# A change to a kernel

A Trainium2 kernel in raw Bass. Each change is traced through the code before it is run; then its result is given, and at the end why.

## The inputs

From the reference program:

~~~python
D_MODEL = 1024
BATCH = 1
SEQ = 512
DEPTH = 2
N_MIXERS = 2
N_GLA_LAYERS = (DEPTH + 1) // 2
N_SWA_LAYERS = DEPTH // 2
GLA_HEADS = 4
GLA_DK = D_MODEL // 2
GLA_DV = D_MODEL
GLA_HK = GLA_DK // GLA_HEADS
GLA_HV = GLA_DV // GLA_HEADS
GLA_GATE_RANK = 16
GLA_GATE_NORMALIZER = 16.0
GLA_CHUNK = 64
GLA_IN = 2 * GLA_DK + 2 * GLA_DV + GLA_GATE_RANK
SWA_HEAD_DIM = 64
SWA_Q_HEADS = D_MODEL // SWA_HEAD_DIM
SWA_GROUP = 8
SWA_KV_HEADS = SWA_Q_HEADS // SWA_GROUP
SWA_WINDOW = 128
SWA_BLOCK = SWA_WINDOW
SWA_IN = (SWA_Q_HEADS + 2 * SWA_KV_HEADS) * SWA_HEAD_DIM
D_FF = 4 * D_MODEL
NORM_EPS = 1e-6
POOL_WINDOWS = (2, 4, 8, 16)
POOL_GROUP = D_MODEL // 8
POOL_WIDTH = POOL_GROUP * len(POOL_WINDOWS)
SSM_D_INNER = D_MODEL
SSM_HEAD_DIM = 64
SSM_HEADS = SSM_D_INNER // SSM_HEAD_DIM
SSM_GROUPS = 2
SSM_STATE = 128
SSM_CONV = 4
SSM_CHUNK = 128
SSM_CONV_DIM = SSM_D_INNER + 2 * SSM_GROUPS * SSM_STATE
EVEN_IN = POOL_WIDTH + SSM_D_INNER + SSM_CONV_DIM + SSM_HEADS
def setup_inputs(seed=0):
    out = dict(first_inputs(seed))
    for name, value in second_inputs(seed + 1).items():
        if name != "x":
            out[name + "_2"] = value
    return out
def setup_inputs(seed=0):
    import zlib
    import numpy as np
    out = dict(_drawn_inputs(seed))
    spreads = {}
    factors = {'gla_b_gate_up': 8.0,
     'swa_sinks': 7.274,
     'pool_scale_2': 3.714,
     'conv_b_2': 8.0,
     'd_skip_2': 8.0,
     'ssm_norm_w_2': 4.522,
     'q_norm_w_2': 8.0,
     'kv_norm_w_2': 5.023,
     'fgate_b_2': 29.944}
    for name, (base, spread) in spreads.items():
        noise = np.random.default_rng([zlib.crc32(name.encode()), seed]).standard_normal(out[name].shape)
        drawn = base * np.exp(spread * noise) if base else spread * noise
        out[name] = __import__('jax').numpy.asarray(drawn.astype(out[name].dtype))
    for name, factor in factors.items():
        out[name] = (out[name] * factor).astype(out[name].dtype)
    return out
~~~

## The kernel

This version passes the check below. Parts that the changes do not touch are left out, as marked.

~~~python
from contextlib import ExitStack
import numpy as np
import concourse.bass as bass
from concourse import mybir
F32 = mybir.dt.float32
F32R = mybir.dt.float32r
U32 = mybir.dt.uint32
BF16 = mybir.dt.bfloat16
ALU = mybir.AluOpType
ACT = mybir.ActivationFunctionType
AX = mybir.AxisListType.X
P = 128
T = 512
NT = 4
D = 1024
NEG = -1.0e30
ALPHA = 4.0 ** 0.25
NS = 6
# ... lines 19 to 26 stand in the diff
NR_ = 968
def shape_constants():
    i = np.arange(P)
    s, c = i[:, None], i[None, :]
    k = np.zeros((P, NCONST), np.float32)
    k[:, C_ID:C_ID + P] = s == c
    k[:, C_TRIB:C_TRIB + P] = (s <= c) & (s // 64 == c // 64)
# ... lines 34 to 40 stand in the diff
    bands = np.zeros((P, 4, 3, P), np.float32)
    for g, w in enumerate((2, 4, 8, 16)):
        cur = ((s <= c) & (s > c - w)).astype(np.float32)
        bands[:, g, 0] = cur / np.minimum(c + 1, w) - (s == c)
        bands[:, g, 1] = cur / w - (s == c)
        bands[:, g, 2] = (s - P > c - w).astype(np.float32) / w
    half = 16
    f = np.power(np.float32(10000.0), -np.arange(half, dtype=np.float32) / np.float32(half)).astype(np.float32)
    ang = (np.arange(T, dtype=np.float32)[:, None] * f[None, :]).astype(np.float32)
    rope = np.zeros((96, 2 * T + 96), np.float32)
    rope[:64, 0:T] = 1.0
    rope[64:80, 0:T] = rope[80:96, 0:T] = np.cos(ang).T
    rope[64:80, T:2 * T] = rope[80:96, T:2 * T] = np.sin(ang).T
# ... lines 54 to 57 left out
class Queue:
    def __init__(self, sem, link):
        self.sem, self.link = sem, link
        self.ops, self.n, self.seen = [], 0, {}
    def wait(self, *producers):
        for p in producers:
            if p is None:
                continue
            if isinstance(p, list):
                self.wait(*p)
                continue
            sem, value = p
            if self.seen.get(sem.name, 0) < value:
                self.seen[sem.name] = value
                self.ops.append((0, sem, value))
    def do(self, ins, *producers, sig=True, free=False):
        self.wait(*producers)
        if self.link and self.n and not free:
            self.wait((self.sem, self.n))
        if sig:
            self.n += 1
            self.ops.append((1, ins, self.sem, 1))
            return (self.sem, self.n)
        self.ops.append((1, ins, None, 0))
    def dma(self, out, in_, sem, *producers):
        self.wait(*producers)
        self.ops.append((1, lambda e, out=out, in_=in_: e.dma_start(out, in_), sem, 16))
# ... lines 85 to 92 left out
def program(nc, d, out):
    with ExitStack() as ctx:
        base = [(nc.sbuf_base + 31) // 32 * 32]
        end = nc.sbuf_top
        def at(name, off, shape, dt=F32):
            return nc.alloc_sbuf_tensor_at(name, shape, dt, offset=off)
        def sb(name, shape, dt=F32):
            n = int(np.prod(shape[1:])) * 4
            t = at(name, base[0], shape, dt)
            base[0] += (n + 31) // 32 * 32
            return t
        sems = {}
        def sem(name):
            if name not in sems:
                sems[name] = ctx.enter_context(nc.semaphore(name))
# ... lines 108 to 113 stand in the diff
        al_off = base[0]
        AL = sb("AL", [P, 8, T], F32R)
        WS = sb("WS", [P, NS, RW])
        WH = sb("WH", [P, NS, RW], F32R)
        WL = sb("WL", [P, NS, RW], F32R)
        CK = sb("CK", [P, NCONST])
        VC = sb("VC", [P, NV])
        ROWS = sb("ROWS", [P, NR_])
        ST = sb("ST", [P, 256])
        JUNK = sb("JUNK", [P, D])
# ... lines 124 to 129 stand in the diff
        room = end - s_off
        assert room >= 16 * T * 8 + 4096, room
        PS = [ctx.enter_context(nc.psum_tensor(f"PS{i}", [P, 512], F32)) for i in range(8)]
        def region(prefix, off, limit):
            pos = [off]
            def take(name, shape, dt=F32):
                n = int(np.prod(shape[1:])) * 4
                t = at(prefix + name, pos[0], shape, dt)
                pos[0] += (n + 31) // 32 * 32
                assert pos[0] <= limit, (prefix, name, pos[0] - limit)
                return t
            return take
        IDENT = CK[:, C_ID:C_ID + P]
        TRIB = CK[:, C_TRIB:C_TRIB + P]
# ... lines 144 to 150 stand in the diff
        HL = take("HL", [P, 16, T], F32R)
        HT = take("HT", [P, 2, T])
        take = region("g_", s_off, end)
        gQ = take("Q", [P, 4, T])
        gK = take("K", [P, 4, T])
        gKI = take("KI", [P, 4, T])
        gKE = take("KE", [P, NT, 4, P])
        gLA = take("LA", [P, NT, T])
# ... lines 159 to 165 stand in the diff
        take = region("s_", s_off, end)
        sQ = take("Q", [P, 8, T])
        sK = take("K", [P, 2, T])
# ... lines 169 to 171 left out
        take = region("e_", s_off, end)
        eXS = take("XS", [P, NT, D])
# ... lines 174 to 178 left out
        ePL = take("PL", [P, 4, T], F32R)
        eBAND = take("BAND", [P, 12, P])
# ... lines 181 to 186 stand in the diff
        eACC1 = TB[:, :, :].rearrange("p a (b n) -> p (a b) n", b=2)
        eST = JUNK[:, :].rearrange("p (g n) -> p g n", g=2)
        eL = at("e_L", ah_off, [P, 3, NT, P])
        eM = at("e_M", ah_off + 3 * NT * P * 4, [P, 3, NT, P])
        eXE = at("e_XE", al_off, [P, 3, T])
        eTM = at("e_TM", al_off + 3 * T * 4, [P, 2, T])
        take = region("o_", s_off, end)
# ... lines 194 to 197 left out
        oMK = take("MK", [96, 8, T])
        oMV = take("MV", [P, NT, T])
# ... lines 200 to 206 stand in the diff
        qsem = {k: sem("q_" + k) for k in ("pe", "act", "dve", "pool", "sp")}
        wsem = [sem(f"w{i}") for i in range(NS)]
        def emission(stream):
# ... lines 210 to 216 left out
            def load(q, pieces, *producers):
                s = sem(f"ld{nsem[0]}")
                nsem[0] += 1
                for o, i in pieces:
                    q.dma(o, i, s, *producers)
                return (s, 16 * len(pieces))
            def row(ap, n):
                return ap.rearrange("(o n) -> o n", o=1).broadcast_to((P, n))
            bf = [None] * 8
            conv_tok, used = {}, {}
            def wdma(i):
# ... lines 228 to 230 left out
                for c, w, ap in src:
# ... lines 232 to 234 left out
                    sp.dma(dst, ap, wsem[i % NS], conv_tok.get(i - NS))
                wtot[i] = wtot.get(i - NS, 0) + 16 * len(src)
            def prep_act(i):
# ... lines 238 to 241 left out
                conv_tok[i] = [act.do(lambda e: e.activation(WH[:, s, 0:w], WS[:, s, 0:w], ACT.Copy),
                                      (wsem[s], wtot[i]), used.get(i - NS), free=True)]
# ... lines 244 to 252 left out
            def prep(i):
                prep_act(i)
                prep_pool(i)
            wtot = {}
            def gemm_steps(kind, src, nk, xs, banks, ready, mw=P, head=None, on_token=None, finish=None, tail=None):
# ... lines 258 to 262 left out
                def three(i, w, kc, m, sig, cs=slice(0, T)):
# ... lines 264 to 273 left out
                    for j, (lt, r) in enumerate(trio):
                        tok = pe.do(lambda e, o=o, lt=lt, r=r, st=(kc == 0 and j == 0 and cs.start == 0), sp_=(kc == nk - 1 and j == 2):
                                    e.matmul(o, lt, r, start=st, stop=sp_, skip_group_check=head is not None),
                                    sig=(sig and j == 2))
# ... lines 278 to 329 left out
            def run(steps, fills):
                k = 0
                while True:
                    try:
                        next(steps)
                    except StopIteration as stop:
                        return stop.value
                    if k in fills:
                        fills[k]()
                    k += 1
            def gemm(*a, **k):
                steps = gemm_steps(*a, **k)
                while True:
                    try:
                        next(steps)
                    except StopIteration as stop:
                        return stop.value
            def cols(w, c0, n, rows=None):
                def src(kc):
                    return [(0, n, w[kc * P:(kc + 1) * P, c0:c0 + n])]
                return src
            def split(h, l, src, producers, gain=None):
                if gain is None:
                    a = act.do(lambda e: e.activation(h, src, ACT.Copy), *producers, free=True)
                    v = dve.do(lambda e: e.tensor_tensor(l, src, h.bitcast(F32), ALU.subtract), a, *producers, free=True)
                else:
                    a = act.do(lambda e: e.activation(h, src, ACT.Copy, scale=gain), *producers, free=True)
                    v = dve.do(lambda e: e.scalar_tensor_tensor(l, src, gain, h.bitcast(F32), ALU.mult, ALU.subtract),
                               a, *producers, free=True)
                return [a, v]
# ... lines 360 to 378 left out
            AHL = [(AH[:, k, :], AL[:, k, :]) for k in range(8)]
# ... lines 380 to 388 left out
            tki = load(act, [(CK[:, 0:C_PW + 16], d["k_const"][:, 0:C_PW + 16])])
# ... lines 390 to 402 left out
            def vcol(c):
                return VC[:, c:c + 1]
            def feat_half(src, toks, half, banks, gain, ready, free):
                hs = slice(256 * half, 256 * half + 256)
                for j in range(4):
                    b = banks[j]
                    pe.wait(bf[b])
                    for c in range(2):
                        for t in range(2):
                            pe.wait(toks[2 * half + t])
                            tok = pe.do(lambda e, b=b, c=c, t=t, j=j: e.transpose(
                                PS[b][:, (2 * c + t) * P:(2 * c + t + 1) * P], src(2 * half + t, 2 * j + c), IDENT),
                                sig=(c == 1 and t == 1))
# ... lines 416 to 438 left out
            def ms_eps(o, i, *producers):
                return dve.do(lambda e: e.tensor_scalar(o, i, 1.0 / D, 1e-6, ALU.mult, ALU.add), *producers, free=True)
            def norm_in(t, xt):
                return sumsq(X[:, t, :], JUNK[:, :], stc(5, t), xt)
# ... lines 443 to 450 left out
            def first_norm(xt, gain):
                toks = [None] * NT
# ... lines 453 to 463 stand in the diff
                yw = [[None, None] for _ in range(NT)]
                e0, p1, xn, sq, p2, hn = ([None] * NT for _ in range(6))
                tb = [None] * NT
                xn = list(xt)
                def put(t, cg, b, tok):
# ... lines 469 to 474 left out
                    else:
                        q = TB[:, t // 2, (t % 2) * 512:(t % 2) * 512 + 512]
# ... lines 477 to 507 left out
                def on_token(m, tok):
# ... lines 509 to 515 left out
                def finish(tok, preps):
# ... lines 517 to 558 left out
                done = run(gemm_steps("T", wsrc(0), nk, xs, banks, ready), fills)
# ... lines 560 to 628 left out
            def swiglu(layer, ready, mid, xt, last=None):
# ... lines 630 to 634 left out
                for g0, g1 in ((0, 6), (6, 11)):
                    hr = []
                    for g in range(g0, g1):
# ... lines 638 to 642 left out
                        if g == 0:
                            tgb = load(act, [(GB[:, 0, :], row(d["ln_ffn_g_2"][layer], D)),
# ... lines 645 to 665 left out
                    for cg in range(2):
# ... lines 667 to 669 left out
                        for t in range(NT):
                            b = banks[t]
                            o = X[:, t, cg * 512:(cg + 1) * 512]
                            v = dve.do(lambda e, o=o, b=b: e.scalar_tensor_tensor(o, o, ALPHA, PS[b][:, :], ALU.mult,
                                                                                 ALU.add), done[t], ot[t], free=True)
# ... lines 675 to 677 left out
            w = d["gla_w_in"][0]
            gA = nextb()
            gB = nextb()
# ... lines 681 to 686 stand in the diff
            qt, kt, kx, ke, vt = [], [], [], [], []
            for h in range(4):
                v = dve.do(lambda e, h=h: e.tensor_scalar(gQ[:, h, :], PS[gA[h]][:, :], 128.0 ** -0.5, None, ALU.mult),
                           done[h])
                bf[gA[h]] = [v]
                qt.append(v)
# ... lines 693 to 695 left out
            done = gemm("F", rsrc, 8, AHL, [gB[0]], ready)
# ... lines 697 to 714 left out
            done = run(gemm_steps("F", cols(w, 512, 512), 8, AHL, gC, ready),
                       {2: lambda: (gate_in(0), gate_in(1)), 3: lambda: (gate_in(2), gate_in(3)),
                        4: lambda: gate_act(ACT.Abs), 5: lambda: gate_act(ACT.Exp, scale=-1.0),
                        6: lambda: gate_act(ACT.Ln, bias=1.0)})
# ... lines 719 to 754 left out
            done = run(gemm_steps("T", cols(w, 1024, 512), 8, AHL, gA, ready),
                       {3: lambda: decays(0), 4: lambda: decays(1), 6: lambda: decays(2), 7: lambda: decays(3)})
            v_evac(0, gA, done)
            tket = [None] * NT
            def end_keys(t):
                b = gA[t]
                pe.wait(bf[b], ke)
                for h in range(4):
                    tok = pe.do(lambda e, h=h: e.transpose(PS[b][:, h * P:(h + 1) * P], gK[:, h, t * P:(t + 1) * P], IDENT),
                                sig=(h == 3))
# ... lines 765 to 767 left out
            done = run(gemm_steps("T", cols(w, 1536, 512), 8, AHL, gB, ready),
                       {4: lambda: end_keys(0), 5: lambda: end_keys(1), 6: lambda: end_keys(2), 7: lambda: end_keys(3)})
# ... lines 770 to 785 left out
            def state(n):
                t, rs_ = n // 2, slice(64 * (n % 2), 64 * (n % 2) + 64)
                for h in range(4):
# ... lines 789 to 791 left out
                    tok = pe.do(lambda e, h=h, b=b: e.matmul(PS[b][:, (h % 2) * 256:(h % 2) * 256 + 256], gKE[rs_, t, h, :],
                                                             Y[rs_, t, h * 256:(h + 1) * 256], start=True, stop=True),
                                sig=(h % 2 == 1))
# ... lines 795 to 806 left out
            def outputs(t):
                k = t % 2
                for h in range(4):
                    b, oc = ob[h], slice((h % 2) * 256, (h % 2) * 256 + 256)
                    if h % 2 == 0:
                        pe.wait(bf[b])
                    pe.do(lambda e, b=b, oc=oc, h=h: e.matmul(PS[b][:, oc], gAT[:, k, h, :], Y[:, t, h * 256:(h + 1) * 256],
                                                              start=True, stop=False, skip_group_check=True), att[t], vt,
                          sig=False)
                    for cc in range(2):
                        nn = 2 * t + cc
                        if nn > 0:
                            tok = pe.do(lambda e, b=b, oc=oc, h=h, nn=nn, cc=cc: e.matmul(
                                PS[b][64 * cc:64 * cc + 64, oc], gQ[:, h, nn * 64:nn * 64 + 64], gS[:, nn % 2, h, :],
                                start=False, stop=True, skip_group_check=True), sready[nn])
                inter[2 * t] = inter[2 * t + 1] = at_free[k] = tok
            def normed(t):
                tok = (pe.sem, pe.n)
                gn = ROWS[:, R_GN:R_GN + 256]
                for h in range(4):
                    b, oc = ob[h], slice((h % 2) * 256, (h % 2) * 256 + 256)
                    a = act.do(lambda e, b=b, oc=oc, h=h: e.activation(JUNK[:, 0:256], PS[b][:, oc], ACT.Square,
                                                                       accum_out=ST[:, 80 + h:81 + h]), tok)
                r = rstd(ST[:, 84:88], ST[:, 80:84], 4, 1e-6, 1.0 / 256, a, tki)
                for h in range(4):
                    b, oc = ob[h], slice((h % 2) * 256, (h % 2) * 256 + 256)
                    v = dve.do(lambda e, b=b, oc=oc, h=h: e.scalar_tensor_tensor(
                        Y[:, t, h * 256:(h + 1) * 256], PS[b][:, oc], ST[:, 84 + h:85 + h], gn, ALU.mult, ALU.mult), r, tr,
                        free=True)
                    bf[b] = [v]
                od[t] = v
            def chunk_a(t):
                return lambda: (scores(t), state(2 * t))
            def chunk_b(t):
                return lambda: outputs(t)
            def chunk_c(t):
                return lambda: (state(2 * t + 1), normed(t))
            gt = [[None, None] for _ in range(NT)]
            def gated(t, cg, tok):
                o = gG[:, t, cg * 512:(cg + 1) * 512]
                a = act.do(lambda e: e.activation(o, PS[gA[t]][:, :], ACT.Silu), tok, free=True)
                bf[gA[t]] = [a]
                gt[t][cg] = a
# ... lines 850 to 869 stand in the diff
                for i in preps:
# ... lines 871 to 877 stand in the diff
            xt, ready, mid = rms_close(lambda cg: cols(d["gla_w_out"][0], cg * 512, 512), 8, AHL, ready, None, GB[:, 0, :],
                                       tgb, tx, V_MLPPRE, mid=mid)
            xt, ready, mid = mlp_relu2(0, ready, mid, GB[:, 1, :], tgb, xt, V_MIXPRE + 8)
            def attention(groups, SB_, PTB, free):
# ... lines 882 to 884 left out
                before = [(pe.sem, pe.n), (act.sem, act.n), (dve.sem, dve.n)]
# ... lines 886 to 905 left out
                for u in range(n + 6):
# ... lines 907 to 917 left out
                    if 0 <= v < n:
                        G2, hs2 = units[v]
                        k2, b2, nb = v % ns, pbank(), len(hs2) * G2["W"] // P
                        pe.wait(bf[b2], pd[v])
# ... lines 922 to 929 left out
                    if 0 <= w_ < n:
# ... lines 931 to 937 left out
                        for i in range(0, H3, per):
                            c0 = hs3[i] // 2
                            o = PS[ob][64 * par:64 * par + 64, c0 * P:(c0 + per) * P]
                            for kb in range(nk3):
                                tv_ = pe.do(lambda e, o=o, i=i, kb=kb, G3=G3, hs3=hs3, p4=p4, per=per, nk3=nk3: e.matmul(
                                    o.rearrange("p (h n) -> p h n", h=per), G3["v"](hs3[i], kb), p4[:, i:i + per, kb, :],
                                    start=(kb == 0), stop=(kb == nk3 - 1), skip_group_check=True),
                                    sig=(i + per == H3 and kb == nk3 - 1))
# ... lines 946 to 1041 left out
            def ksrc(kc):
                r = slice(kc * P, (kc + 1) * P)
                return [(64 * j, 64, w[r, 1024 + 64 * (j // 2):1088 + 64 * (j // 2)]) for j in range(4)]
# ... lines 1045 to 1058 left out
            def swa_group(t, kv):
                W = P if t == 0 else 2 * P
# ... lines 1061 to 1079 left out
            hdone = (pe.sem, pe.n)
            jfree = (act.sem, act.n)
            te = load(act, [(eBAND[:, :, :].rearrange("p a b -> p (a b)"), d["k_band"]),
                            (ePW[:, :, :], d["pool_w_2"][0].rearrange("g c d -> c g d"))], hdone)
            def log1p_exp_neg_abs(z, t1, u, dd, ln):
                a = act.do(lambda e: e.activation(t1, z, ACT.Abs), (dve.sem, dve.n))
# ... lines 1086 to 1102 left out
            for t in range(NT):
                v = dve.do(lambda e, t=t, b=bA[t]: e.tensor_copy(U[:, t, :], PS[b][:, :]), done[t], (act.sem, act.n))
# ... lines 1105 to 1109 left out
            def conv(g, banks, done):
                sums_ = [None] * 4
                def taps(m):
                    c, b = 4 * g + m, banks[m]
                    acc = eCV[:, m, :]
                    v = act.do(lambda e: e.activation(acc, PS[b][:, :], ACT.Identity, bias=vcol(V_CB + c),
                                                      scale=vcol(V_CW + 36 + c)), done[m], cvf[m], tvc, free=True)
# ... lines 1117 to 1145 left out
            done = run(gemm_steps("F", dsrc, 8, AHL, [bA[0]], ready), {0: c2[0], 4: c2[1]})
            tdt = dve.do(lambda e: e.tensor_copy(eAT[:, :], PS[bA[0]][0:16, :]), done[0], free=True)
            bf[bA[0]] = [tdt]
            D_ = {}
# ... lines 1150 to 1164 left out
            def b_tokens():
                D_["bt"] = []
                for g in range(2):
                    b = bB[1 + g]
                    pe.wait(bf[b], cva[8 + g])
                    for t in range(NT):
                        tok = pe.do(lambda e, g=g, t=t, b=b: e.transpose(PS[b][:, t * P:(t + 1) * P],
                                                                         eBC[:, g, t * P:(t + 1) * P], IDENT),
                                    sig=(t == 3))
# ... lines 1174 to 1177 left out
            def sums():
                b = bB[3]
                pe.wait(bf[b], D_["da"])
# ... lines 1181 to 1186 left out
                D_["acs"] = v
                v = dve.do(lambda e: e.tensor_tensor(DTf[4], PS[b][:, 64:128], DTf[2], ALU.subtract), v)
                v2 = dve.do(lambda e: e.tensor_copy(DTf[5], PS[b][:, 64:128]), v)
                bf[b] = [v2]
                D_["na"] = dve.do(lambda e: e.tensor_scalar(DTf[6], DTf[2], -1.0, None, ALU.mult), v2)
                act.do(lambda e: e.activation(DTf[3], DTf[2], ACT.Exp), v)
                act.do(lambda e: e.activation(DTf[4], DTf[4], ACT.Exp), v)
                D_["e"] = act.do(lambda e: e.activation(DTf[5], DTf[5], ACT.Exp), v2)
                D_["dd"] = dve.do(lambda e: e.tensor_tensor(DTf[4], DTf[4], DTf[0], ALU.mult), D_["e"])
            def acs_rows():
                b = bB[0]
                pe.wait(bf[b], D_["acs"])
# ... lines 1199 to 1205 stand in the diff
            c0 = conv(0, b0, done)
            done = run(gemm_steps("F", cols(w, 2048, 512), 8, AHL, bB, ready),
# ... lines 1208 to 1211 left out
            def z_cols(cg, banks, fills):
                done = run(gemm_steps("T", cols(w, 512 + cg * 512, 512), 8, AHL, banks, ready), fills)
                for t in range(NT):
                    zt[t][cg] = act.do(lambda e, t=t, b=banks[t]: e.activation(Y[:, t, cg * 512:(cg + 1) * 512],
                                                                              PS[b][:, :], ACT.Silu), done[t], xt,
# ... lines 1217 to 1303 left out
            def combine(g, ytok):
                gs = slice(g * T, (g + 1) * T)
                def add(t):
# ... lines 1307 to 1336 left out
            tok_df = (pe.sem, pe.n)
            pooled = (pe.sem, pe.n)
# ... lines 1339 to 1349 left out
            for u in range(18):
                for f, t in work.get(u, []):
                    f(t, u // 8)
# ... lines 1353 to 1360 stand in the diff
                        ld[u] = act.do(lambda e, t=t, u=u, b=b, k=k: e.activation(
                            eL[:, k, t, :], PS[b][:, t * P:(t + 1) * P], ACT.Exp, bias=DT[6][:, t, u:u + 1]), tok,
                            D_["na"], free_a, md[u - 3] if u > 2 else None, free=True)
                    bf[b] = [ld[u]]
                    for t in range(NT):
                        md[u] = dve.do(lambda e, t=t, u=u, k=k, g=g: e.scalar_tensor_tensor(
                            eM[:, k, t, :], eL[:, k, t, :], DT[0][:, t, u:u + 1], eCB[:, g, t, :], ALU.mult, ALU.mult), ld[u],
                            D_["cb%d" % g], yd[u - 3] if u > 2 else None, free=True)
                v = u - 2
                if v >= 0:
                    k = v % 3
                    pe.wait(md[v], xst[v // 8])
                    for t in range(NT):
                        if v % 8 == 0:
                            pe.wait(bf[bB[t]])
                        yd[v] = pe.do(lambda e, t=t, v=v, k=k: e.matmul(
                            PS[bB[t]][:, (v % 8) * 64:(v % 8) * 64 + 64], eM[:, k, t, :], eXS[:, t, v * 64:v * 64 + 64],
# ... lines 1378 to 1391 stand in the diff
            xt, ready, mid = swiglu(0, ready, mid, xt)
            w = d["odd_w_in_2"][0]
            hdone = (pe.sem, pe.n)
            tro = load(act, [(oROPE[:, :], d["k_rope"])], hdone)
            b1 = nextb()
            b2 = nextb()
# ... lines 1398 to 1400 left out
            done = gemm("T", lsrc, 8, AHL, b1, ready, head=mid)
# ... lines 1402 to 1406 left out
            F = [oF[:, j, :].rearrange("p (t e) -> p t e", t=NT) for j in range(4)]
# ... lines 1408 to 1417 left out
            v = pool.do(lambda e: e.memset(TB[:, 0, 0:384], 0.0), (act.sem, act.n))
            tk4 = pool.do(lambda e: e.tensor_copy(kr4[:, :, 64:96], Y[:, :, 768:800]), v, lt)
            R_ = {}
# ... lines 1421 to 1429 left out
            def gate_sums():
                b = b1[0]
                pe.wait(bf[b], tlf)
                for t in range(NT):
                    for s in range(t + 1):
                        tok = pe.do(lambda e, t=t, s=s: e.matmul(PS[b][:, t * 8:t * 8 + 8], TRI if s == t else ONES,
                                                                 F[0][:, s, :], start=(s == 0), stop=(s == t)),
                                    sig=(t == 3 and s == 3))
                R_["f"] = dve.do(lambda e: e.tensor_copy(oF[:, 1, :], PS[b][:, 0:32]), tok)
                bf[b] = [R_["f"]]
            def gate_rows():
                b = b1[1]
                pe.wait(bf[b], R_["f"])
# ... lines 1443 to 1449 stand in the diff
                pe.wait(bf[b], tk4)
                for t in range(NT):
                    tok = pe.do(lambda e, t=t: e.transpose(PS[b][0:96, t * P:(t + 1) * P], TB[:, 0, t * 96:(t + 1) * 96],
                                                           IDENT), sig=(t == 3))
                R_["k0"] = dve.do(lambda e: e.tensor_copy(KR, PS[b][0:96, :]), tok, (act.sem, act.n))
                bf[b] = [R_["k0"]]
            def key_rotated():
                R_["k"] = rotate(KR, b1[3], 0, R_["k0"])
            done = run(gemm_steps("T", cols(w, 1544, 512), 8, AHL, b2, ready),
                       {3: key_rows, 5: key_rotated, 6: gate_sums, 7: gate_rows})
            for t in range(NT):
                v = dve.do(lambda e, t=t: e.tensor_copy(Y[:, t, 0:512], PS[b2[t]][:, :]), done[t], xt, free=True)
# ... lines 1462 to 1477 left out
            for m in range(4):
                v = dve.do(lambda e, m=m: e.tensor_scalar(oQ[:, m, :], PS[b1[m]][:, :], 0.125, None, ALU.mult), done[m],
                           free=True)
                bf[b1[m]] = [v]
                qt.append(v)
            done = gemm("F", cols(w, 512, 512), 8, AHL, b2, ready)
            for m in range(4):
                v = act.do(lambda e, m=m: e.activation(oK[:, m, :], PS[b2[m]][:, :], ACT.Copy), done[m], free=True)
                bf[b2[m]] = [v]
                kt.append(v)
            ltok = {}
            def lat_rows(c, b):
                pe.wait(bf[b], nt_)
# ... lines 1491 to 1535 stand in the diff
            for g in range(2):
                bk = (b1, b2)[g]
                done = run(gemm_steps("F", cols(wq, g * 384, 384), 4, AHL[0:4], bk, ready[0:4], mw=96),
                           {k: lambda k=k: query_rotated(k) for k in range(4)} if g else {})
                free_a = done
                for m in range(4):
                    v = act.do(lambda e, h=4 * g + m, b=bk[m]: e.activation(oMQ[:, h, :], PS[b][0:96, :], ACT.Copy,
                                                                            scale=96.0 ** -0.5), done[m], free=True)
                    bf[bk[m]] = [v]
                    mq0.append(v)
# ... lines 1546 to 1553 stand in the diff
                if h % 2:
                    query_rotated(4 + h // 2)
            def causal_group(fox, t):
                W = (t + 1) * P
                def score(o, h):
                    rs_ = slice(64 * (h % 2), 64 * (h % 2) + 64)
                    if fox:
                        pe.do(lambda e: e.matmul(o, oQ[rs_, h // 2, t * P:W], oK[rs_, h // 2, 0:W], start=True, stop=False,
                                                 skip_group_check=True), qt, kt, sig=False)
                    else:
                        pe.do(lambda e: e.matmul(o, oMQ[:, h, t * P:W], oMK[:, h, 0:W], start=True, stop=False,
                                                 skip_group_check=True), mq, mk, sig=False)
                def place(o, src, h, after):
                    return dve.do(lambda e: e.scalar_tensor_tensor(o, src, F[1][:, t, h:h + 1], oNF[:, h, 0:W], ALU.add,
                                                                   ALU.add), fg, after, free=True)
                vv = oV if fox else oMV
                c = 0 if fox else 512
                return dict(t=t, c=c // P, W=W, mw=P, units=head_units(W), score=score, place=place if fox else None, sink=None,
                            v=lambda h, kb: vv[:, kb, h * 64:h * 64 + 64], out=Y[:, t, c:c + 512], ofree=ofree,
                            hold=fox, shared=False)
            ofree = (pe.sem, pe.n)
# ... lines 1575 to 1584 stand in the diff
            return found, dict(tensor=pe, scalar=act, vector=dve, gpsimd=pool, sync=sp)
        found, _ = emission([])
        found, queues = emission(found)
# ... lines 1588 to 1625 left out
~~~

## The check

Each version is built for the chip and then run in the instruction-level simulator with its race detector on. The run must end, and the outputs must be finite and agree with the reference within bounds. A version can fail by a data race, a semaphore race, a deadlock, NaN or inf, wrong values, a read of memory that it has not written, or a refusal by the build. The simulator fills memory that was never written with NaN and refuses most reads of bytes that still belong to an earlier tile. The race detector takes semaphore waits and drains, with what follows from them, as order. Queue order serves between TensorE's matmuls and transposes, except in the row-tile case below; on another engine it does not order a compute instruction's write after an earlier compute instruction's read, whatever the distance. It also counts as data races, when nothing orders them, two engines on one PSUM bank and 32-partition quadrant, reads included; two matmuls from different row tiles of one tiling mode into one bank and quadrant; and two Pool instructions in which different Q7 cores both read or both write the same 16 partitions, the cores being counted from each operand's start partition. A wait on an engine's compute instruction covers its earlier compute instructions. Most reads of SBUF or PSUM bytes last written under another tensor's name are refused, padding included.

## Change 1, to the kernel above

~~~diff
--- before.py
+++ after.py
@@ -19,8 +19,8 @@
 HEAD = 6
 TAIL = 6
 RW = 512
-C_ID, C_PW, C_TRIB, C_TRI, C_ONE, C_NEGM, C_NEGC, C_SWA = 0, 128, 144, 272, 400, 528, 656, 784
-NCONST = 1040
+C_ID, C_PW, C_TRIB, C_TRI, C_ONE, C_NEGM, C_SWA = 0, 128, 144, 272, 400, 528, 656
+NCONST = 912
 V_MIXPRE, V_MLPPRE, V_BQ, V_BK, V_PSC, V_CW, V_CB, V_SN, V_QN, V_KN = 0, 16, 32, 40, 42, 46, 94, 106, 114, 118
 NV = 120
 R_BG, R_GN, R_BV, R_SINK, R_DTB, R_ALOG, R_DSK, R_FB = 0, 512, 768, 896, 912, 928, 944, 960
@@ -34,7 +34,6 @@
     k[:, C_TRI:C_TRI + P] = s <= c
     k[:, C_ONE:C_ONE + P] = 1.0
     k[:, C_NEGM:C_NEGM + P] = np.where(s <= c, 0.0, NEG)
-    k[:, C_NEGC:C_NEGC + P] = np.where(c <= s, 0.0, NEG)
     j = np.arange(2 * P)[None, :]
     k[:, C_SWA:C_SWA + 2 * P] = np.where((j > s) & (j <= s + P), 0.0, NEG)
     k[:, C_PW:C_PW + 16] = -0.5
@@ -108,6 +107,7 @@
             return sems[name]
         X = sb("X", [P, NT, D])
         Y = sb("Y", [P, NT, D])
+        tb_off = base[0]
         TB = sb("TB", [P, 2, D])
         ah_off = base[0]
         AH = sb("AH", [P, 8, T], F32R)
@@ -124,6 +124,7 @@
         SM = sb("SM", [P, 3, 4, 8])
         NSINK = sb("NSINK", [P, 16])
         MB = sb("MB", [P, 7 * P], BF16)
+        PAIR = sb("PAIR", [48, 16], F32R)
         gb_off = base[0]
         GB = sb("GB", [P, 3, D])
         s_off = base[0]
@@ -144,7 +145,6 @@
         TRI = CK[:, C_TRI:C_TRI + P]
         ONES = CK[:, C_ONE:C_ONE + P]
         NEGM = CK[:, C_NEGM:C_NEGM + P]
-        NEGC = CK[:, C_NEGC:C_NEGC + P]
         SWAM = CK[:, C_SWA:C_SWA + 2 * P]
         take = region("h_", s_off, end)
         HH = take("HH", [P, 16, T], F32R)
@@ -159,7 +159,6 @@
         gG = take("G", [P, NT, D])
         gS = take("S", [P, 2, 4, 256])
         gAT = take("AT", [P, 2, 4, P])
-        gGLR = take("GLR", [P, NT, 16])
         gGLT = JUNK[0:16, T:2 * T]
         gWG = take("WG", [16, T])
         gBL = take("BL", [P, 2, 4, 8])
@@ -181,6 +180,7 @@
         ePW = take("PW", [P, 4, P])
         eDT = take("DT", [P, 10, 64])
         eAT = take("AT", [16, T])
+        eAR = take("AR", [48, T], F32R)
         take = region("eg_", gb_off, s_off)
         eACC0 = take("ACC0", [P, NT, T])
         eDF = take("DF", [P, 2, T])
@@ -200,7 +200,7 @@
         oROPE = take("ROPE", [96, 2 * T + 96])
         oF = take("F", [P, 4, 32])
         oNF = at("o_NF", ah_off, [P, 8, T])
-        oFT = TB[0:8, 1, T:2 * T]
+        oFR = at("o_FR", tb_off + (D + T) * 4, [48, T], F32R)
         take = region("og_", gb_off, s_off)
         oS = take("S", [P, 4, 512])
         oPT = take("PT", [P, 2, 512])
@@ -453,11 +453,13 @@
                 def tile(t):
                     toks[t] = norm_out(t, norm_mid(t, norm_in(t, xt[t])))
                 tile(0), tile(1)
-                for i in range(NS):
+                for i in range(4):
                     prep(i)
                 ready = [[None, None] for _ in range(8)]
                 banks = nextb()
                 drain(feat_half(y_tile, toks, 0, banks, gain, ready, None))
+                for i in range(4, NS):
+                    prep(i)
                 tile(2), tile(3)
                 return ready, lambda: drain(feat_half(y_tile, toks, 1, banks, gain, ready, None))
             def rms_close(wsrc, nk, xs, ready, other, w_row, wtok, xt, gain, free=None, mid=None):
@@ -681,6 +683,8 @@
             done = gemm("F", cols(w, 0, 512), 8, AHL, gA, ready, head=mid)
             act.do(lambda e: e.activation(MB[:, 0:2 * P], SWAM, ACT.Copy), tk)
             tmb = act.do(lambda e: e.activation(MB[:, 2 * P:3 * P], IDENT, ACT.Copy), tki)
+            tpair = dve.do(lambda e: e.tensor_tensor(PAIR[:, :], CK[0:48, C_ID:C_ID + 16], CK[0:48, C_ID + 32:C_ID + 48],
+                                                     ALU.add), tki)
             tns = dve.do(lambda e: e.tensor_scalar(NSINK[:, :], ROWS[:, R_SINK:R_SINK + 16], -1.0, None, ALU.mult), tr)
             tgb = load(act, [(GB[:, 0, :], row(d["ln_mix_post"][0], D)), (GB[:, 1, :], row(d["ln_mlp_post"][0], D))])
             tz = pool.do(lambda e: e.memset(gAT[:, :, :, :], 0.0))
@@ -850,20 +854,22 @@
             def product(t, cg):
                 o, y = gG[:, t, cg * 512:(cg + 1) * 512], Y[:, t, cg * 512:(cg + 1) * 512]
                 gt[t][cg] = dve.do(lambda e: e.tensor_tensor(o, o, y, ALU.mult), gt[t][cg], od[t], free=True)
-            done = run(gemm_steps("T", cols(w, 2048, 512), 8, AHL, gA, ready),
-                       {0: chunk_a(0), 1: chunk_b(0), 2: chunk_c(0), 4: chunk_a(1), 5: chunk_b(1), 6: chunk_c(1)})
-            for t in range(NT):
-                gated(t, 0, done[t])
+            def first_done(tok, preps):
+                gated(3, 0, tok)
+                for i in preps:
+                    prep(i)
+            run(gemm_steps("T", cols(w, 2048, 512), 8, AHL, gA, ready, on_token=lambda m, tok: gated(m, 0, tok),
+                           finish=first_done, tail=1),
+                {0: chunk_a(0), 1: chunk_b(0), 2: chunk_c(0), 4: chunk_a(1), 5: chunk_b(1), 6: chunk_c(1)})
             fr = [[None, None] for _ in range(8)]
             def g_tile(t, kc):
                 return gG[:, t, kc * P:(kc + 1) * P]
             gD = [gB[1], gB[2], gB[0], gB[3]]
             def on_token(m, tok):
-                if m == 0:
-                    for t in range(NT):
-                        product(t, 0)
                 gated(m, 1, tok)
                 product(m, 1)
+                if m == 1:
+                    product(2, 0), product(3, 0)
             def finish(tok, preps):
                 gated(3, 1, tok)
                 product(3, 1)
@@ -871,7 +877,8 @@
                     prep(i)
                 drain(feat_half(g_tile, gt, 0, gD, None, fr, [tok]))
             run(gemm_steps("T", cols(w, 2560, 512), 8, AHL, gA, ready, on_token=on_token, finish=finish, tail=2),
-                {0: chunk_a(2), 1: chunk_b(2), 2: chunk_c(2), 4: chunk_a(3), 5: lambda: (outputs(3), normed(3))})
+                {0: chunk_a(2), 1: chunk_b(2), 2: chunk_c(2), 3: lambda: (product(0, 0), product(1, 0)), 4: chunk_a(3),
+                 5: lambda: (outputs(3), normed(3))})
             ready = fr
             mid = lambda: drain(feat_half(g_tile, gt, 1, gD, None, fr, None))
             bset[0] = 0 if gA is BA else 1
@@ -1199,7 +1206,10 @@
                 for t in range(NT):
                     tok = pe.do(lambda e, t=t: e.transpose(PS[b][0:16, t * P:(t + 1) * P], DT[2][:, t, :], IDENT),
                                 sig=(t == 3))
-                D_["at"] = dve.do(lambda e: e.tensor_copy(eAT[:, :], PS[b][0:16, :]), tok)
+                act.do(lambda e: e.activation(eAR[0:32, :], CK[0:32, 0:T], ACT.Copy, scale=0.0), tok, free=True)
+                h = act.do(lambda e: e.activation(eAR[0:16, :], PS[b][0:16, :], ACT.Copy), tok)
+                D_["at"] = dve.do(lambda e: e.tensor_tensor(eAR[32:48, :], PS[b][0:16, :], eAR[0:16, :].bitcast(F32),
+                                                            ALU.subtract), h)
                 bf[b] = [D_["at"]]
             b0 = bA[1:] + bA[:1]
             done = run(gemm_steps("F", cols(w, 1536, 512), 8, AHL, b0, ready), {0: c2[2], 1: c2[3], 2: c2[4], 3: dt_chain, 4: b_tokens, 7: sums})
@@ -1353,8 +1363,8 @@
                 if u < 16:
                     g, k, b = u // 8, u % 3, bA[2 + u % 2]
                     pe.wait(bf[b], D_["at"], tmk, tmb)
-                    pe.do(lambda e, u=u, b=b: e.matmul(PS[b][:, :], CK[0:16, C_ID + u:C_ID + u + 1].broadcast_to((16, P)),
-                                                       eAT[:, :], start=True, stop=False, skip_group_check=True), sig=False)
+                    pe.do(lambda e, u=u, b=b: e.matmul(PS[b][:, :], PAIR[:, u:u + 1].broadcast_to((48, P)), eAR[:, :],
+                                                       start=True, stop=False, skip_group_check=True), tpair, sig=False)
                     tok = pe.do(lambda e, b=b: e.matmul(PS[b][:, :], MB[:, 2 * P:3 * P], MB[:, 3 * P:7 * P], start=False,
                                                         stop=True, skip_group_check=True))
                     for t in range(NT):
@@ -1378,14 +1388,16 @@
                             start=True, stop=True), sig=(t == 3))
                     if v % 8 == 7:
                         combine(v // 8, yd[v])
-            tgb = load(act, [(GB[:, 0, :], row(d["ln_mix_g_2"][0], D)), (GB[:, 1, :], row(d["ln_mix_b_2"][0], D))],
-                       (pool.sem, pool.n), (dve.sem, dve.n))
             xs = [(ePH[:, k, :], ePL[:, k, :]) for k in range(4)] + AHL
             fr = [[None, None] for _ in range(8)]
             free_s = [(pe.sem, pe.n), (dve.sem, dve.n)]
+            free_gb = [(pool.sem, pool.n), (dve.sem, dve.n)]
+            tgb = []
             def ssm_feat():
                 for half in range(2):
                     drain(feat_half(y_tile, yn, half, bB, V_SN, fr, free_s))
+                tgb.append(load(act, [(GB[:, 0, :], row(d["ln_mix_g_2"][0], D)),
+                                      (GB[:, 1, :], row(d["ln_mix_b_2"][0], D))], free_gb))
             bset[0] = 0 if bA is BA else 1
             xt, ready, mid = ln_close(lambda cg: cols(d["even_w_out_2"][0], cg * 512, 512), 12, xs, pr + fr, ALPHA,
                                       GB[:, 0, :], GB[:, 1, :], tgb, xt, fills={3: ssm_feat})
@@ -1443,7 +1455,10 @@
                 for t in range(NT):
                     tok = pe.do(lambda e, t=t: e.transpose(PS[b][0:8, t * P:(t + 1) * P], F[1][:, t, :], IDENT),
                                 sig=(t == 3))
-                R_["ft"] = dve.do(lambda e: e.tensor_scalar(oFT, PS[b][0:8, :], -1.0, None, ALU.mult), tok)
+                act.do(lambda e: e.activation(oFR[:, :], CK[0:48, 0:T], ACT.Copy, scale=0.0), tok, free=True)
+                a = act.do(lambda e: e.activation(oFR[0:8, :], PS[b][0:8, :], ACT.Copy, scale=-1.0), tok)
+                R_["ft"] = dve.do(lambda e: e.scalar_tensor_tensor(oFR[32:40, :], PS[b][0:8, :], -1.0,
+                                                                   oFR[0:8, :].bitcast(F32), ALU.mult, ALU.subtract), a)
                 bf[b] = [R_["ft"]]
             def key_rows():
                 b = b1[2]
@@ -1491,45 +1506,37 @@
                 for t in range(NT):
                     ltok[c] = pe.do(lambda e, t=t: e.transpose(PS[b][:, t * P:(t + 1) * P], Y[:, t, c * P:(c + 1) * P],
                                                                IDENT), sig=(t == 3))
-            def lat_split(c, b):
-                ready[c] = bf[b] = split(AH[:, c, :], AL[:, c, :], PS[b][:, :], [ltok[c], done],
-                                         vcol(V_QN + c if c < 4 else V_KN + c - 4))
+                lready[c] = bf[b] = split(AH[:, c, :], AL[:, c, :], PS[b][:, :], [ltok[c]],
+                                          vcol(V_QN + c if c < 4 else V_KN + c - 4))
+            lready = [None] * 6
             done = run(gemm_steps("T", cols(w, 1024, 512), 8, AHL, b1, ready),
-                       {4: lambda: lat_rows(4, b2[0]), 5: lambda: lat_rows(5, b2[1]), 6: lambda: lat_rows(0, b2[2]),
-                        7: lambda: lat_rows(1, b2[3])})
-            ready = [None] * 6
-            lat_split(4, b2[0]), lat_split(5, b2[1])
+                       {2: lambda: lat_rows(0, b2[0]), 3: lambda: lat_rows(1, b2[1]), 4: lambda: lat_rows(4, b2[2]),
+                        5: lambda: lat_rows(5, b2[3]), 6: lambda: lat_rows(2, b2[0]), 7: lambda: lat_rows(3, b2[1])})
+            ready = lready
             for t in range(NT):
                 v = act.do(lambda e, t=t: e.activation(oV[:, t, :], PS[b1[t]][:, :], ACT.Copy), done[t], free=True)
                 bf[b1[t]] = [v]
                 vt.append(v)
-            lat_split(0, b2[2]), lat_split(1, b2[3])
             wq, wkv = d["w_uq_2"][0], d["w_ukv_2"][0]
             mq, mk, mv, mq0 = [], [], [], []
-            for g in range(2):
-                bk = (b2, b1)[g]
-                done = gemm("F", cols(wkv, g * 512, 512), 2, AHL[4:6], bk, ready[4:6])
-                for m in range(4):
-                    h = 4 * g + m
-                    if g == 0:
-                        v = dve.do(lambda e, h=h, b=bk[m]: e.tensor_copy(oMK[0:64, h, :], PS[b][0:64, :]), done[m],
-                                   free=True)
-                    else:
-                        v = act.do(lambda e, h=h, b=bk[m]: e.activation(oMK[0:64, h, :], PS[b][0:64, :], ACT.Copy), done[m],
-                                   free=True)
-                    bf[bk[m]] = [v]
-                    p = pool.do(lambda e, h=h: e.tensor_copy(oMK[64:96, h, :], TB[64:96, 1, 0:512]), R_["k"])
+            def ksrc(kc):
+                return [(0, 512, wkv[kc * P:(kc + 1) * P, :].rearrange("p (h z n) -> p h z n", h=8, z=2)[:, :, 0, :])]
+            bK = [b2[2], b2[3], b2[0], b2[1]]
+            done = gemm("F", ksrc, 2, AHL[4:6], bK, ready[4:6])
+            for m in range(4):
+                for z in range(2):
+                    v = dve.do(lambda e, m=m, z=z: e.tensor_copy(oMK[0:64, 2 * m + z, :],
+                                                                 PS[bK[m]][64 * z:64 * z + 64, :]), done[m], free=True)
+                    p = pool.do(lambda e, m=m, z=z: e.tensor_copy(oMK[64:96, 2 * m + z, :], TB[64:96, 1, 0:512]), R_["k"])
                     pool.wait(p)
                     mk += [v, p]
-                if g == 0:
-                    lat_rows(2, b1[0]), lat_rows(3, b1[1])
-                    lat_split(2, b1[0]), lat_split(3, b1[1])
+                bf[bK[m]] = [v]
             def vsrc(kc):
                 return [(0, 512, wkv[kc * P:(kc + 1) * P, :].rearrange("p (h z n) -> p h z n", h=8, z=2)[:, :, 1, :])]
-            done = gemm("T", vsrc, 2, AHL[4:6], b2, ready[4:6])
+            done = gemm("T", vsrc, 2, AHL[4:6], b1, ready[4:6])
             for t in range(NT):
-                v = dve.do(lambda e, t=t: e.tensor_copy(oMV[:, t, :], PS[b2[t]][:, :]), done[t], free=True)
-                bf[b2[t]] = [v]
+                v = act.do(lambda e, t=t: e.activation(oMV[:, t, :], PS[b1[t]][:, :], ACT.Copy), done[t], free=True)
+                bf[b1[t]] = [v]
                 mv.append(v)
             def query_rotated(h):
                 mq.append(rotate(oMQ[:, h, :], (b1, b2)[h // 4][h % 4], h % 2, mq0[h]))
@@ -1546,8 +1553,8 @@
             fg = []
             for h in range(8):
                 b = b1[h % 4]
-                tok = pe.do(lambda e, h=h, b=b: e.matmul(PS[b][:, :], CK[0:8, C_ID + h:C_ID + h + 1].broadcast_to((8, P)),
-                                                         oFT, start=True, stop=True), R_["ft"], bf[b])
+                tok = pe.do(lambda e, h=h, b=b: e.matmul(PS[b][:, :], PAIR[:, h:h + 1].broadcast_to((48, P)), oFR[:, :],
+                                                         start=True, stop=True), R_["ft"], bf[b])
                 v = act.do(lambda e, h=h, b=b: e.activation(oNF[:, h, :], PS[b][:, :], ACT.Copy), tok, free_a, free=True)
                 bf[b] = [v]
                 fg.append(v)
@@ -1575,10 +1582,13 @@
             pe.wait(vt, mv)
             gl = [causal_group(f, t) for f in (True, False) for t in range(NT)]
             ready = attention(gl, [oS[:, j, :] for j in range(4)] + [JUNK[:, 512:1024]], [oPT[:, 0, :], oPT[:, 1, :], JUNK[:, 0:512]], free_a)
-            tgb = load(act, [(GB[:, 0, :], row(d["ln_mix_g_2"][1], D)), (GB[:, 1, :], row(d["ln_mix_b_2"][1], D))],
-                       (pe.sem, pe.n), (dve.sem, dve.n))
+            free_gb = [(pe.sem, pe.n), (dve.sem, dve.n)]
+            tgb = []
+            def close_rows():
+                tgb.append(load(act, [(GB[:, 0, :], row(d["ln_mix_g_2"][1], D)),
+                                      (GB[:, 1, :], row(d["ln_mix_b_2"][1], D))], free_gb))
             xt, ready, mid = ln_close(lambda cg: cols(d["odd_w_out_2"][0], cg * 512, 512), 8, AHL, ready, ALPHA, GB[:, 0, :],
-                                      GB[:, 1, :], tgb, xt)
+                                      GB[:, 1, :], tgb, xt, fills={2: close_rows})
             so = sem("out")
             swiglu(1, ready, mid, xt, last=lambda t, tok: sp.dma(out[0, t * P:(t + 1) * P, :], X[:, t, :], so, tok))
             sp.ops.append((0, so, 16 * NT))
~~~

### Trace

1. Diff in order.
- Constants: NEGC goes, C_SWA is 656, NCONST is 912.
- `tb_off`; new `PAIR` [48,16] F32R; `gGLR` removed; new `eAR` [48,T]; `oFR` at `tb_off + (D + T) * 4`, in place of `oFT`.
- `first_norm`: preps 4 and 5 move after the first `feat_half`.
- `tpair` is made on VectorE.
- GLA gate: evacuation by `on_token`, `tail=1`; products move to fill 3 and m == 1.
- `acs_rows` and the SSM row broadcast use hi/lo in `eAR`.
- GB row loads move into fills at two closes.
- `gate_rows` and the `fg` matmul use `oFR`.
- Latent splits move into the fills of the running gemm; K and V projections change layout, banks and engines.

2. Constants and space. C_SWA+256 = 912 = NCONST, so the table is consistent. CK shrinks by 512 bytes and PAIR adds 64, so `s_off` falls by 448. The g_ region loses 256 bytes of GLR. The e_ region gains 2048 bytes for eAR, a net 1600 against its limit. Lines 174 to 178 are left out, so no total can be formed. `gGLR` and NEGC have no printed use left.

3. PAIR. `CK[0:48, C_ID:C_ID+16] + CK[0:48, C_ID+32:C_ID+48]` gives 1 at p = j and at p = j+32, and 0 in rows 16 to 31. Columns 0 to 47 lie inside the `tki` load (0 to 143). Both SBUF inputs start in quadrant 0, so the VectorE hang over differing input quadrants does not arise. All 48 rows are written under PAIR.

4. `first_norm`. Each prep waits only on DMA, earlier `used` tokens and its own conversion tokens, and indices 0 to 5 are all prepared before the return. Only the ScalarE queue order changes.

5. GLA gate, first run. Is fill 6 still reached with `tail=1`? The generator lines are left out. The passing run with `tail=2` has fills 0 to 5, which for nk = 8 fits one yield per step before the tail; `tail=1` then gives 0 to 6. `gated(m,0)` waits on that bank's final token and sets `bf[gA[m]]`; m = 3 comes through `first_done`.

6. Products, second run. At fill 3, product(0,0) and (1,0) need gt[0][0], gt[1][0] and od[0], od[1]. Both `normed` calls ran in `chunk_c(0)` and `chunk_c(1)` of the first run. product(2,0) and (3,0) are emitted at m == 1, after fill 5 set od[3]. product(m,1) follows gated(m,1). `feat_half` half 0 waits on gt[0], gt[1] and half 1 on gt[2], gt[3]; every entry is a VectorE token by then.

7. `acs_rows`. The zeroing writes eAR[0:32] from CK[0:32, 0:512]. Does that span hold uninitialised bytes or infinities? Columns 0 to 511 cover ID, PW, TRIB, TRI and most of ONE; the -1e30 mask starts at 528. ScalarE waited on `tk` for SWAM long before, although the exact pieces of that load are left out. `h` is not free, so it waits on `(act.sem, act.n)` and the overlap on rows 0 to 15 is ordered. VectorE waits on `h` and writes 32:48. Rows 0 to 47 are then all defined: hi, zero, lo. ScalarE and VectorE read PS[b] in turn, since the second waits on the first. `bf[b]` holds the later one.

8. The eAR matmul. PAIR column u selects rows u and u+32, so the sum is hi + lo. Both operands are F32R and K = 48. `pe.wait(bf[b], D_["at"], ...)` covers zeroing, hi and lo. Accuracy: the remainder is itself rounded, leaving an error far below the value's leading bits, like the gemm's own split.

9. `oFR`. TB[:,1,T] starts at byte (1024+512)*4 = 6144, which matches, and 512 floats end exactly at TB's end. The key rows in TB[...,1,0:512] do not overlap. Could ScalarE's zeroing overtake an earlier reader of TB? It waits on `tok`, a PE transpose issued after PE waited on `R_["f"]` (VectorE) and, in `key_rows` at fill 3, on `tk4` (Pool). A wait on an engine's compute instruction covers its earlier compute instructions, so both are ordered. Then `a` self-waits and VectorE waits on `a`. Rows 0 to 47 are written; hi sits in 0:8, lo in 32:40. Sign: (-PS) - hi is right. The printed reads are through `oFR`; `rotate`'s scratch is in unseen lines.

10. GB loads. `free_gb` keeps the same tokens as the old loads. `tgb` becomes a list filled at fill 3 or 2; `wait` recurses into lists. The consumers inside `ln_close` are left out, but fills run inside the first gemm of that close, and a list appended there is full before code after `done`. No printed user of GB's bytes lies between the old and new places.

11. Latent splits. Before, `split` waited on `[ltok[c], done]`; now only `[ltok[c]]`, while the gemm still reads `AHL`. Is AH[:,c,:] overwritten before its matmuls have read it? Fills: c=0 at 2, 1 at 3, 4 at 4, 5 at 5, 2 at 6, 3 at 7. Each has c ≤ fill. `ltok[c]` comes from PE transposes queued after step k. The Trainium skill states that TensorE matmuls complete in program order, so `ltok[c]` covers the reads of slices up to k. c=4 and c=5 are tight: they need step k's matmuls emitted before yield k. The generator's body is left out; `run` calls `next(steps)` first and then `fills[k]`, which fits a yield at the step's end.

12. Banks there. c=2 reuses b2[0] at fill 6; `pe.wait(bf[b], nt_)` covers both parts of c=0's split. The gemm uses b1, so no bank is shared. `lready` is bound before the run, and the running gemm holds the old `ready` list. Every wait names an already emitted token, so no cycle forms.

13. K projection. z=0 of "(h z n)" gives columns h*64+n; block m holds heads 2m (rows 0:64) and 2m+1 (64:128). The copy from 64z into oMK[0:64, 2m+z] matches. VectorE may read quadrant 2 of PSUM and write quadrant 0. The source has the form that `vsrc` already uses. Pool copies wait on each other and write rows 64:96 only.

14. V and Q. V goes to b1, waiting on oV's evacuation; ScalarE empties it and sets `bf`. Q group 0 then waits on that in b1. PE has waited on `lready` VectorE tokens, so `done` also orders the new ScalarE writer of oMV after older VectorE work. oNF over AH still waits on `free_a`, after the last Q gemm.

15. Weighing. No fault was followed to an end. The riskiest new access is the in-flight overwrite of AH[:,4,:] and AH[:,5,:]; it closes with `[ltok[c]]` behind step k if the yield follows the step's matmuls. Remaining doubt lies there, in `tail=1` and in the e_ total. The forecast is a pass.

Verdict before the run: it passes the check (chance of passing: 80 in 100).

### Result

The version passed the check.

## Why change 1 passed

A near version failed with a data race:

~~~text
PsumBankConflict: PSUM bank conflict (core 0): PE WRITE(PS6) and the earlier PE WRITE(PS6) both use PSUM bank 6, partitions 0-31, and nothing orders them: the earlier instruction is PE instruction #5987 and engine PE is only synchronized with PE instructions through #5969. PSUM collision: two Tensor Engine matmuls from different row tiles (stationary operands at SBUF partitions 0 and 32, tiling mode 32x128) write the same PSUM bank quadrant (partitions 0-127 and 0-127) without ordering. The PE array runs different row tiles of one tiling mode concurrently; on trn2 this is NRT error 1004 (PSUM_COLLISION) at 4 or more fp32 columns per matmul and silently wrong sums at 1-2 columns.
[cut]
~~~

From that version to this one:

~~~diff
--- before.py
+++ after.py
@@ -125,5 +125,5 @@
         NSINK = sb("NSINK", [P, 16])
         MB = sb("MB", [P, 7 * P], BF16)
-        IR = sb("IR", [48, 48], F32R)
+        PAIR = sb("PAIR", [48, 16], F32R)
         gb_off = base[0]
         GB = sb("GB", [P, 3, D])
@@ -684,5 +684,6 @@
             act.do(lambda e: e.activation(MB[:, 0:2 * P], SWAM, ACT.Copy), tk)
             tmb = act.do(lambda e: e.activation(MB[:, 2 * P:3 * P], IDENT, ACT.Copy), tki)
-            tir = act.do(lambda e: e.activation(IR[:, :], CK[0:48, C_ID:C_ID + 48], ACT.Copy), tki)
+            tpair = dve.do(lambda e: e.tensor_tensor(PAIR[:, :], CK[0:48, C_ID:C_ID + 16], CK[0:48, C_ID + 32:C_ID + 48],
+                                                     ALU.add), tki)
             tns = dve.do(lambda e: e.tensor_scalar(NSINK[:, :], ROWS[:, R_SINK:R_SINK + 16], -1.0, None, ALU.mult), tr)
             tgb = load(act, [(GB[:, 0, :], row(d["ln_mix_post"][0], D)), (GB[:, 1, :], row(d["ln_mlp_post"][0], D))])
@@ -1206,5 +1207,6 @@
                     tok = pe.do(lambda e, t=t: e.transpose(PS[b][0:16, t * P:(t + 1) * P], DT[2][:, t, :], IDENT),
                                 sig=(t == 3))
-                h = act.do(lambda e: e.activation(eAR[0:16, :], PS[b][0:16, :], ACT.Copy), tok, free=True)
+                act.do(lambda e: e.activation(eAR[0:32, :], CK[0:32, 0:T], ACT.Copy, scale=0.0), tok, free=True)
+                h = act.do(lambda e: e.activation(eAR[0:16, :], PS[b][0:16, :], ACT.Copy), tok)
                 D_["at"] = dve.do(lambda e: e.tensor_tensor(eAR[32:48, :], PS[b][0:16, :], eAR[0:16, :].bitcast(F32),
                                                             ALU.subtract), h)
@@ -1362,8 +1364,6 @@
                     g, k, b = u // 8, u % 3, bA[2 + u % 2]
                     pe.wait(bf[b], D_["at"], tmk, tmb)
-                    for r in (0, 32):
-                        pe.do(lambda e, u=u, b=b, r=r: e.matmul(
-                            PS[b][:, :], IR[r:r + 16, r + u:r + u + 1].broadcast_to((16, P)), eAR[r:r + 16, :],
-                            start=(r == 0), stop=False, skip_group_check=True), tir, sig=False)
+                    pe.do(lambda e, u=u, b=b: e.matmul(PS[b][:, :], PAIR[:, u:u + 1].broadcast_to((48, P)), eAR[:, :],
+                                                       start=True, stop=False, skip_group_check=True), tpair, sig=False)
                     tok = pe.do(lambda e, b=b: e.matmul(PS[b][:, :], MB[:, 2 * P:3 * P], MB[:, 3 * P:7 * P], start=False,
                                                         stop=True, skip_group_check=True))
@@ -1456,5 +1456,6 @@
                     tok = pe.do(lambda e, t=t: e.transpose(PS[b][0:8, t * P:(t + 1) * P], F[1][:, t, :], IDENT),
                                 sig=(t == 3))
-                a = act.do(lambda e: e.activation(oFR[0:8, :], PS[b][0:8, :], ACT.Copy, scale=-1.0), tok, free=True)
+                act.do(lambda e: e.activation(oFR[:, :], CK[0:48, 0:T], ACT.Copy, scale=0.0), tok, free=True)
+                a = act.do(lambda e: e.activation(oFR[0:8, :], PS[b][0:8, :], ACT.Copy, scale=-1.0), tok)
                 R_["ft"] = dve.do(lambda e: e.scalar_tensor_tensor(oFR[32:40, :], PS[b][0:8, :], -1.0,
                                                                    oFR[0:8, :].bitcast(F32), ALU.mult, ALU.subtract), a)
@@ -1553,9 +1554,6 @@
             for h in range(8):
                 b = b1[h % 4]
-                pe.wait(R_["ft"], bf[b])
-                for r in (0, 32):
-                    tok = pe.do(lambda e, h=h, b=b, r=r: e.matmul(
-                        PS[b][:, :], IR[r:r + 8, r + h:r + h + 1].broadcast_to((8, P)), oFR[r:r + 8, :], start=(r == 0),
-                        stop=(r == 32)), sig=(r == 32))
+                tok = pe.do(lambda e, h=h, b=b: e.matmul(PS[b][:, :], PAIR[:, h:h + 1].broadcast_to((48, P)), oFR[:, :],
+                                                         start=True, stop=True), R_["ft"], bf[b])
                 v = act.do(lambda e, h=h, b=b: e.activation(oNF[:, h, :], PS[b][:, :], ACT.Copy), tok, free_a, free=True)
                 bf[b] = [v]
~~~

The easiest break was the hi/lo broadcast. Hi and lo sit at partitions 0 and 32, so two small matmuls would come from different row tiles and write one PSUM bank. This version issues one matmul over 48 rows: `PAIR[:, u:u + 1].broadcast_to((48, P)), eAR[:, :]`. PAIR has ones at rows u and u+32, so the array itself sums both halves.

The single matmul also reads the rows between, which must be finite, since zero times NaN is NaN. `activation(eAR[0:32, :], CK[0:32, 0:T], ACT.Copy, scale=0.0)` and its `oFR[:, :]` twin write them first; CK columns 0 to 511 stop short of the -1e30 masks at 528.

The near version looped `for r in (0, 32)` with `IR[r:r + 16, ...]` or `IR[r:r + 8, ...]`. Its message names stationary operands at partitions 0 and 32, tiling mode 32x128, both writing PS6. The pair is in the SSM loop, which writes `bA[2]`, here PS6; the `fg` loop writes `b1`, banks 0 to 3. The rule, in the check's statement, the message and the skill page on PSUM alike: different row tiles of one tiling mode may not write one bank and quadrant without ordering. The check's statement adds that TensorE queue order does not serve across row tiles. The message and that page give the same chip result, error 1004 or silently wrong sums; no chip run is shown.

The trace in hindsight. Steps 8 and 9 come nearest: "PAIR column u selects rows u and u+32" and the check that rows 0 to 47 are all written. They validate the single matmul's sum and its input rows. The trace never asks about row tiles, the risk that sank the near version, and step 15 names AH instead as the riskiest access.



Step 5 (`tail=1`), step 10 (`ln_close`) and step 11 (yield after the step's matmuls) lean on `gemm_steps` or `ln_close` bodies that are left out; step 2 could form no total; step 9's `rotate` scratch is unseen. The pass settles these for the simulator and the build: the space fits, and the early overwrite of AH raised no race or wrong value. The chip is not run.

To carry over. When a hi/lo split puts two small-K operands at partitions 0 and 32, check whether their products reach PSUM as two matmuls from different row tiles into one bank, or as one matmul spanning both whose filler rows are written with finite values first.
